# A change to a kernel

A Trainium2 kernel in raw Bass. Each change is traced through the code before it is run; then its result is given, and at the end why.

## The inputs

From the reference program:

~~~python
D_MODEL = 2048
BATCH = 1
SEQ = 256
DEPTH = 1
HEAD_DIM = 128
D_MIX = D_MODEL
N_MIX_HEADS = D_MIX // HEAD_DIM
N_GMLP_GROUPS = N_MIX_HEADS // 4
N_RET_HEADS = (N_MIX_HEADS - N_GMLP_GROUPS) // 2
N_MLA_HEADS = N_MIX_HEADS - N_GMLP_GROUPS - N_RET_HEADS
RET_WIDTH = N_RET_HEADS * HEAD_DIM
MLA_WIDTH = N_MLA_HEADS * HEAD_DIM
GMLP_WIDTH = N_GMLP_GROUPS * HEAD_DIM
Q_LORA_RANK = D_MODEL // 4
KV_LORA_RANK = 512
QK_NOPE_DIM = 128
QK_ROPE_DIM = 64
V_HEAD_DIM = HEAD_DIM
QK_HEAD_DIM = QK_NOPE_DIM + QK_ROPE_DIM
CHUNK = 128
BLOCK_Q = 128
D_FF = ((8 * D_MODEL // 3 + 255) // 256) * 256
ROPE_BASE = 10000.0
EPS = 1e-6
IN_SIZES = [RET_WIDTH, RET_WIDTH, RET_WIDTH, RET_WIDTH,
            Q_LORA_RANK, KV_LORA_RANK, QK_ROPE_DIM,
            GMLP_WIDTH, GMLP_WIDTH]
IN_SPLITS = [int(s) for s in np.cumsum(IN_SIZES)[:-1]]
D_IN = int(sum(IN_SIZES))
kernel_name = "hybrid_retention_mla_gmlp_swiglu"
_drawn_inputs = setup_inputs
def setup_inputs(seed: int = 0) -> dict:
    key = jax.random.key(seed)
    ks = jax.random.split(key, 20)
    f32 = jnp.float32
    def w(k, shape, fan_in):
        return jax.random.normal(k, shape, f32) * (fan_in ** -0.5)
    def gain(k, shape):
        return 1.0 + 0.02 * jax.random.normal(k, shape, f32)
    L = DEPTH
    tri = jnp.tril(jnp.ones((CHUNK, CHUNK), f32))
    w_s = jax.random.normal(ks[10], (L, N_GMLP_GROUPS, CHUNK, CHUNK), f32) * (CHUNK ** -0.5) * tri
    return {
        "x": jax.random.normal(ks[0], (BATCH, SEQ, D_MODEL), f32),
        "positions": jnp.broadcast_to(jnp.arange(SEQ, dtype=jnp.int32), (BATCH, SEQ)),
        "attn_norm": gain(ks[1], (L, D_MODEL)),
        "w_in": w(ks[2], (L, D_MODEL, D_IN), D_MODEL),
        "mla_q_norm": gain(ks[3], (L, Q_LORA_RANK)),
        "w_uq": w(ks[4], (L, Q_LORA_RANK, N_MLA_HEADS * QK_HEAD_DIM), Q_LORA_RANK),
        "mla_kv_norm": gain(ks[5], (L, KV_LORA_RANK)),
        "w_ukv": w(ks[6], (L, KV_LORA_RANK, N_MLA_HEADS * (QK_NOPE_DIM + V_HEAD_DIM)), KV_LORA_RANK),
        "gmlp_v_norm": gain(ks[7], (L, GMLP_WIDTH)),
        "gmlp_w_s": w_s,
        "gmlp_b_s": 1.0 + 0.02 * jax.random.normal(ks[11], (L, N_GMLP_GROUPS, CHUNK), f32),
        "mix_norm": gain(ks[12], (L, D_MIX)),
        "w_out": w(ks[13], (L, D_MIX, D_MODEL), D_MIX),
        "ffn_norm": gain(ks[14], (L, D_MODEL)),
        "w_gate": w(ks[15], (L, D_MODEL, D_FF), D_MODEL),
        "w_up": w(ks[16], (L, D_MODEL, D_FF), D_MODEL),
        "w_down": w(ks[17], (L, D_FF, D_MODEL), D_FF),
        "final_norm": gain(ks[18], (D_MODEL,)),
    }
def setup_inputs(seed=0):
    import zlib
    import numpy as np
    out = dict(_drawn_inputs(seed))
    spreads = {}
    factors = {'mla_q_norm': 6.444,
     'mla_kv_norm': 4.258,
     'gmlp_v_norm': 8.0,
     'gmlp_b_s': 8.0,
     'mix_norm': 4.099,
     'ffn_norm': 4.75,
     'final_norm': 2.828}
    for name, (base, spread) in spreads.items():
        noise = np.random.default_rng([zlib.crc32(name.encode()), seed]).standard_normal(out[name].shape)
        drawn = base * np.exp(spread * noise) if base else spread * noise
        out[name] = __import__('jax').numpy.asarray(drawn.astype(out[name].dtype))
    for name, factor in factors.items():
        out[name] = (out[name] * factor).astype(out[name].dtype)
    return out
~~~

## The kernel

This version passes the check below. Parts that the changes do not touch are left out, as marked.

~~~python
from contextlib import ExitStack
import numpy as np
import concourse.bass as bass
from concourse import mybir
F32 = mybir.dt.float32
F32R = mybir.dt.float32r
I32 = mybir.dt.int32
ACT = mybir.ActivationFunctionType
ALU = mybir.AluOpType
AX = mybir.AxisListType
P = 128
TOK = 2
D = 2048
KT = D // P
COLS = 512
KC = 4
RING = 4
AHEAD = 3
RH, MH, GH = 6, 6, 4
QK = 192
PE_W = 64
D_FF = 5632
FS = D_FF // COLS
HKT = D_FF // P
EPS = 1e-6
G_ATTN, G_Q, G_KV, G_MIX, G_FFN, G_BS, G_ROWS = 0, 16, 20, 24, 40, 56, 60
C0 = 24
UQ0 = 36
UKV0 = 39
G0 = 42
O0 = 50
FF0 = 66
FB = KT // 2
DN0 = FF0 + FS * FB
N_CHUNKS = DN0 + HKT
SUMS = (0, 2, 4)
NS = len(SUMS)
ACT_OUT = 768
C_BASE, GU_BASE, GV_BASE = 3072, 4160, 4672
C_W = [512, 288, 288]
OUT_ORDER = [(0, 0), (1, 0), (0, 1), (1, 1), (0, 2), (1, 2), (0, 3), (1, 3)] + [
    (s, g) for s in (2, 3) for g in range(4)]
READERS = {"rt": "a", "rs": "v", "ro": "a", "cq": "av", "ck": "av", "pt": "a",
           "ms": "v", "ptr": "a", "mo": "a", "gs": "v", "yt": "av", "xt2": "av", "xs2": "a"}
UNITS = {}
X_PIECES = [(0, 2), (2, 4), (4, 8), (8, 12), (12, 16)]
def put(step, *units):
    UNITS.setdefault(step, []).extend(units)
# ... lines 49 to 55 left out
put(38, ("yt", 0))
put(39, ("yt", 1), ("yt", 2))
put(40, ("pt", 0), ("pt", 1))
MS0 = 42
for _s in range(MS0, MS0 + MH + 2):
    for _kind, _lag in (("mo", 2), ("ptr", 1), ("ms", 0)):
        if 0 <= _s - MS0 - _lag < MH:
            put(_s, (_kind, _s - MS0 - _lag))
put(49, ("gs", 0))
put(50, ("gs", 1))
put(51, ("yt", 3), ("yt", 4), ("yt", 5))
put(54, ("yt", 6), ("yt", 7))
for _step, _pairs in ((58, (0, 1)), (59, (2, 3)), (62, (4, 5)), (FF0, (6, 7))):
    put(_step, *(("xs2" if _pair in SUMS else "xt2", _pair) for _pair in _pairs))
XS_SPLIT = {59: 0, 60: 1, 63: 2}
MID = 51
ORDER = [u for s in sorted(UNITS) for u in UNITS[s]]
INDEX = {u: n for n, u in enumerate(ORDER)}
def read_by(engine, n):
    return sum(engine in READERS[u[0]] for u in ORDER[:n + 1])
def build(nc, t):
    with ExitStack() as ctx:
        base = (nc.sbuf_base + 31) // 32 * 32
        def at(name, offset, shape, dt=F32):
            return nc.alloc_sbuf_tensor_at(name, [P, *shape], dt, offset=base + offset)
        def sem(name):
            return ctx.enter_context(nc.semaphore(name))
        K = 1024
        raw = [at(f"raw{i}", 8 * K * i, [KC, COLS]) for i in range(RING)]
        w_lo = [at(f"w_lo{i}", 8 * K * i, [KC, COLS], F32R) for i in range(RING)]
# ... lines 86 to 88 left out
        t_hi = [at(f"t_hi{i}", 80 * K + 8 * K * i, [4, COLS], F32R) for i in range(2)]
        xin = at("xin", 96 * K, [TOK, D])
        xT_hi = at("xT_hi", 112 * K, [KT, 2 * P], F32R)
        xT_lo = at("xT_lo", 128 * K, [KT, 2 * P], F32R)
        xT_raw = at("xT_raw", 128 * K, [KT, 2 * P])
        xp_hi, xp_lo, offset = [], [], 112 * K
        for p in range(FB):
            blocks = [7, P] if p in SUMS else [2, 2 * P]
            size = 4 * blocks[0] * blocks[1]
            xp_hi.append(at(f"xp_hi{p}", offset, blocks, F32R))
            xp_lo.append(at(f"xp_lo{p}", offset + size, blocks, F32R))
            offset += 2 * size
        H0 = 153 * K
        assert offset <= H0
        hid = at("hid", H0, [HKT, 2 * P])
        mix = at("mix", H0 + 44 * K, [4, COLS])
        gate = at("gate", H0 + 52 * K, [TOK, COLS])
        xf = at("xf", H0 + 56 * K, [8, P])
        dx_hi = [at(f"dx_hi{i}", H0 + 56 * K + 2 * K * i, [2 * P], F32R) for i in range(RING)]
        dx_lo = [at(f"dx_lo{i}", H0 + 57 * K + 2 * K * i, [2 * P], F32R) for i in range(RING)]
        yT_hi = at("yT_hi", H0, [KT, 2 * P], F32R)
        yT_lo = at("yT_lo", H0 + 16 * K, [KT, 2 * P], F32R)
        ckT_hi, ckT_lo = at("ckT_hi", H0 + 8 * K, [4, 2 * P], F32R), at("ckT_lo", H0 + 24 * K, [4, 2 * P], F32R)
        cqT_hi, cqT_lo = at("cqT_hi", H0 + 12 * K, [4, 2 * P], F32R), at("cqT_lo", H0 + 28 * K, [4, 2 * P], F32R)
        Z0 = 64 * K
# ... lines 114 to 118 left out
        def qT(h):
            c = 1536 + (h % 3) * 256
            return z_ret[:, h // 3, c:c + 256]
# ... lines 122 to 145 left out
        SG = Z4 + 9 * K + 512
# ... lines 147 to 155 left out
        SM = H0 + 64 * K
# ... lines 157 to 160 left out
        S = at("stats", SM + 1664, [192])
# ... lines 162 to 164 left out
        def stat(n):
            nonlocal st
            st += n
            assert st <= 192
            return S[:, st - n:st]
# ... lines 170 to 173 left out
            def __init__(self, name, n):
                self.ss, self.rms, self.r = stat(n), stat(n), stat(n)
                self.squared = sem(f"{name}_squared")
                self.summed = sem(f"{name}_summed")
                self.rooted = sem(f"{name}_rooted")
                self.ready = sem(f"{name}_rstd")
# ... lines 180 to 183 left out
        ps = ctx.enter_context(nc.psum_tensor("ps", [P, 8, 512], F32))
        bank = [ps[:, i, :] for i in range(8)]
        def unit_bank(u):
            return bank[4 + INDEX[u] % 4]
# ... lines 188 to 191 left out
        chunk_used = sem("chunk_used")
# ... lines 193 to 200 left out
        unit_act, unit_dve = sem("unit_act"), sem("unit_dve")
# ... lines 202 to 207 left out
        ffn_done, gate_set, hid_made = sem("ffn_done"), sem("gate_set"), sem("hid_made")
# ... lines 209 to 223 left out
        ACC_C, ACC_G, ACC_O = 10, 16, 20
        DONE_C, DONE_G, DONE_O = 6, 9, 11
# ... lines 226 to 231 left out
        def width(n):
            if C0 <= n < UQ0:
                return C_W[(n - C0) // 4]
            return 384 if UQ0 <= n < UKV0 else COLS
# ... lines 236 to 238 left out
            def load(n, slot, src):
                sp.wait_ge(chunk_used, n - (RING - 1))
                k, c = src.shape[1], src.shape[2]
                sp.dma_start(raw[slot][:, 0:k, 0:c], src).then_inc(raw_in[slot], 16)
# ... lines 243 to 268 left out
            def load_rows(n, slot, src):
                sp.wait_ge(chunk_used, n - (RING - 1))
                sp.dma_start(raw[slot][:].rearrange("p a b -> p (a b)").unsqueeze(1), src).then_inc(raw_in[slot], 16)
# ... lines 272 to 284 left out
            def then(ins):
                nonlocal step
                step += 1
                ins.then_inc(pool_step, 1)
                pool.wait_ge(pool_step, step)
# ... lines 290 to 320 left out
        def _(act):
            def high(n, k=KC, c=COLS):
                act.wait_ge(raw_in[n % 4], 16 * (n // 4 + 1))
                nc.scalar.activation(w_hi[n % 4][:, 0:k, 0:c], raw[n % 4][:, 0:k, 0:c], ACT.Copy).then_inc(hi_ready, 1)
            def high_at(i, body, n, k=KC):
                act.wait_ge(raw_in[n % 4], i * (4 * body) + 16 * (n // 4 + 1))
                nc.scalar.activation(w_hi[n % 4][:, 0:k, :], raw[n % 4][:, 0:k, :], ACT.Copy).then_inc(hi_ready, 1)
            def unit(u):
                act.wait_ge(unit_filled, INDEX[u] + 1)
                return unit_bank(u)
            def split_hi(u, dst, gain):
                b, kt = unit(u), 2 * u[1]
                for k in (kt, kt + 1):
                    ins = nc.scalar.activation(dst[:, k, :], b[:, (k - kt) * 256:(k - kt + 1) * 256], ACT.Copy,
                                               scale=gcols[:, gain + k:gain + k + 1])
                ins.then_inc(unit_act, 1)
            def root(norm, n, width):
                act.wait_ge(norm.summed, n)
                nc.scalar.activation(norm.rms, norm.ss, ACT.Sqrt, bias=eps, scale=1.0 / width).then_inc(norm.rooted, 1)
            def sum_squares(norm, n, out, in_, accum):
                if n:
                    act.wait_ge(norm.summed, n)
                nc.scalar.activation(out, in_, ACT.Square, accum_out=accum).then_inc(norm.summed, 1)
# ... lines 344 to 346 left out
            def split_x_hi(piece):
                k0, k1 = X_PIECES[piece]
                act.wait_ge(xT_in[k0 // 4], 16)
                for k in range(k0, k1):
                    ins = nc.scalar.activation(xT_hi[:, k, :], xT_raw[:, k, :], ACT.Copy,
                                               scale=gcols[:, G_ATTN + k:G_ATTN + k + 1])
                ins.then_inc(xT_hi_made, 1)
            def high_half(n, half, landed, made):
                act.wait_ge(landed, 16)
                nc.scalar.activation(w_hi[n][:, half:half + 2, :], raw[n][:, half:half + 2, :], ACT.Copy).then_inc(made, 1)
# ... lines 357 to 364 left out
            def evacuate(n, count, dsts, func=ACT.Copy, scale=None, banks=0, out=acc_free):
                act.wait_ge(acc_done, count + 1)
                for b, dst in enumerate(dsts):
                    if b:
                        act.wait_ge(chunk_used, n + 1)
                    nc.scalar.activation(dst, bank[banks + b][:, 0:dst.shape[-1]], func, scale=scale[:, b:b + 1]).then_inc(out, 1)
# ... lines 371 to 478 left out
            def split_pair_hi(u, b):
                pair = u[1]
                for j in range(2):
                    k = 2 * pair + j
                    ins = nc.scalar.activation(xp_hi[pair][:, j, :], b[:, j * 256:(j + 1) * 256], ACT.Copy,
                                               scale=gcols[:, G_FFN + k:G_FFN + k + 1])
                ins.then_inc(unit_act, 1)
            def fill_sums(u, b):
                pair, s = u[1], SUMS.index(u[1])
                if s:
                    act.wait_ge(xs_made, s)
                for j, blocks in ((0, xf[:, 0:2, :]), (1, xf[:, 2:4, :])):
                    k = 2 * pair + j
                    ins = nc.scalar.activation(blocks, b[:, j * 256:(j + 1) * 256].rearrange("p (t c) -> p t c", t=2),
                                               ACT.Copy, scale=gcols[:, G_FFN + k:G_FFN + k + 1])
                    if j == 0:
                        ins.then_inc(xs_filled, 1)
                ins.then_inc(unit_act, 1)
            def prep_hi(i, q):
                slot, p = (FF0 + q) % 4, q % FB
                act.wait_ge(raw_in[slot], i * (4 * FB) + 16 * ((FF0 + q) // 4 + 1))
                if p not in SUMS:
                    nc.scalar.activation(w_hi[slot][:], raw[slot][:], ACT.Copy).then_inc(hi_ready, 1)
                    return
                s, done = SUMS.index(p), SUMS.index(p) + NS * (q // FB)
                nc.scalar.activation(w_hi[slot][:, 1:4, :], raw[slot][:, 1:4, :], ACT.Copy).then_inc(hi_ready, 1)
                act.wait_ge(sum_step, i * (3 * NS) + 3 * (done + 1))
                nc.scalar.activation(t_hi[s % 2][:], t_sum[s % 2][:], ACT.Copy).then_inc(tops_hi, 1)
            x2_step = {55 + 1: 0, 57: 1, 61: 2, 65: 3}
            for n in range(G0, FF0):
# ... lines 509 to 519 left out
                if n in XS_SPLIT:
                    s = XS_SPLIT[n]
                    act.wait_ge(xs_sum, 3 * s + 3)
                    nc.scalar.activation(xp_hi[SUMS[s]][:], xf[:, 1:8, :], ACT.Copy).then_inc(xs_hi, 1)
                for u in UNITS.get(n, []):
                    kind, h = u
# ... lines 526 to 530 left out
                    elif kind == "ptr":
                        nc.scalar.activation(pT[:], unit(u)[:, 0:384], ACT.Copy).then_inc(unit_act, 1)
                    elif kind == "mo":
                        o = unit(u)
                        act.wait_ge(inverted, h + 1)
                        for b in range(TOK):
                            ins = nc.scalar.activation(y_mla[:, b, h * P:(h + 1) * P], o[:, b * P:(b + 1) * P], ACT.Copy,
                                                       scale=rinv[:, 2 * (h % 3) + b:2 * (h % 3) + b + 1])
                        ins.then_inc(unit_act, 1)
                    elif kind == "yt":
                        split_hi(u, yT_hi, G_MIX)
# ... lines 542 to 551 left out
                if n == G0 + 7:
                    act.wait_ge(unit_act, read_by("a", INDEX[("mo", MH - 1)]))
                    nc.scalar.activation(sq_mla, y_mla[:], ACT.Square).then_inc(nmla.squared, 1)
                if n == O0 + 1:
# ... lines 556 to 566 left out
            def keep_hidden(i, k):
                for u in range(2):
                    act.wait_ge(turned, i * 2 + (u - 1))
                    nc.scalar.activation(hid[:, bass.ds(i * 4 + (2 * u - 4), 2), :].rearrange("p a b -> p (a b)"),
                                         bank[3], ACT.Copy).then_inc(hid_kept, 1)
            def down_hi(i, k):
                n = DN0 + k
                act.wait_ge(raw_in[n % 4], i * 16 + 16 * (n // 4 + 1))
                nc.scalar.activation(w_hi[n % 4][:], raw[n % 4][:], ACT.Copy).then_inc(hi_ready, 1)
                act.wait_ge(hid_kept, 2 * FS if k >= HKT - 4 else 2 * FS - 2)
                nc.scalar.activation(dx_hi[k % 4][:], hid[:, bass.ds(i * 4 + k, 1), :].rearrange("p a b -> p (a b)"),
                                     ACT.Copy).then_inc(dx_split, 1)
            def ffn(i, first=False, last=False):
                for p in range(FB):
                    if p == 0 and first:
                        for u in UNITS[FF0]:
                            act.wait_ge(unit_filled, INDEX[u] + 1)
                            split_pair_hi(u, bank[3])
                    elif p == 0:
                        keep_hidden(i, p)
                    if p == 4:
                        act.wait_ge(mix_done, i * 2 + 1)
                        if not first:
                            act.wait_ge(mixed, i * 2)
                        nc.scalar.activation(mix[:, 0, :], bank[4], ACT.Copy).then_inc(mix_first, 1)
                    if p == FB - 1:
                        if first:
                            act.wait_ge(nx2.ready, 1)
                        for b in range(TOK):
                            act.wait_ge(ffn_done, i * 3 + (2 * b + 1))
                            nc.scalar.activation(gate[:, b, :], bank[b], ACT.Silu,
                                                 scale=nx2.r[:, b:b + 1]).then_inc(gate_set, 1)
                    if last and p + AHEAD >= FB:
                        down_hi(0, p + AHEAD - FB)
                    else:
                        prep_hi(i, p + AHEAD)
                    if first and p == 0:
                        root(nx2, 1, D)
            ffn(0, first=True)
            with act.Fori(1, FS - 1) as i:
                ffn(i)
            ffn(FS - 1, last=True)
            for k in range(4):
                if k == 0:
                    keep_hidden(FS, k)
                    act.wait_ge(chunk_used, DN0)
                    act.dma_start(fnorm[:], t["final_norm"].partition_broadcast(P)).then_inc(fnorm_in, 16)
                down_hi(0, k + AHEAD)
# ... lines 615 to 619 left out
            for b in range(TOK):
# ... lines 621 to 631 left out
                cols = xin[:, b, 0:ACT_OUT]
                nc.scalar.activation(cols, cols, ACT.Copy, scale=nx3.r[:, b:b + 1]).then_inc(scaled_act, 1)
                act.wait_ge(scaled_act, b + 1)
                act.dma_start(out_v[:, b, 0:ACT_OUT], cols).then_inc(out_done, 16)
        @block.vector
        def _(dve):
            step = 0
            def then(ins):
                nonlocal step
                step += 1
                ins.then_inc(dve_step, 1)
                dve.wait_ge(dve_step, step)
            def low(n, k=KC, c=COLS):
                dve.wait_ge(hi_ready, n + 1)
                nc.vector.tensor_tensor(w_lo[n % 4][:, 0:k, 0:c], raw[n % 4][:, 0:k, 0:c],
                                        w_hi[n % 4][:, 0:k, 0:c].bitcast(F32), ALU.subtract).then_inc(lo_ready, 1)
            def low_at(i, body, n, k=KC):
                dve.wait_ge(hi_ready, i * body + (n + 1))
                nc.vector.tensor_tensor(w_lo[n % 4][:, 0:k, :], raw[n % 4][:, 0:k, :],
                                        w_hi[n % 4][:, 0:k, :].bitcast(F32), ALU.subtract).then_inc(lo_ready, 1)
            def filled(u):
                dve.wait_ge(unit_filled, INDEX[u] + 1)
                return unit_bank(u)
            def split_lo(u, dst, hi, gain):
                b, kt = filled(u), 2 * u[1]
                dve.wait_ge(unit_act, read_by("a", INDEX[u]))
                for k in (kt, kt + 1):
                    ins = nc.vector.scalar_tensor_tensor(
                        out=dst[:, k, :], in0=b[:, (k - kt) * 256:(k - kt + 1) * 256],
                        scalar=gcols[:, gain + k:gain + k + 1], in1=hi[:, k, :].bitcast(F32),
                        op0=ALU.mult, op1=ALU.subtract)
                ins.then_inc(unit_dve, 1)
            def sum_heads(norm, squares_of, heads):
                dve.wait_ge(norm.squared, 1)
                nc.vector.tensor_reduce(norm.ss.rearrange("p (t h) -> p t h", t=TOK),
                                        squares_of.rearrange("p t (h d) -> p t h d", h=heads),
                                        AX.X, ALU.add).then_inc(norm.summed, 1)
            def invert(norm):
                dve.wait_ge(norm.rooted, 1)
                nc.vector.reciprocal(norm.r, norm.rms).then_inc(norm.ready, 1)
                dve.wait_ge(norm.ready, 1)
            def scale_heads(norm, y, heads):
                v = y.rearrange("p t (h d) -> p t h d", h=heads)
                r = norm.r.rearrange("p (t h) -> p t h", t=TOK).unsqueeze(3).to_broadcast([P, TOK, heads, P])
                return nc.vector.tensor_tensor(v, v, r, ALU.mult)
            nc.vector.memset(warm[:], 0.0).then_inc(warm_set, 1)
            nc.vector.memset(eps, EPS).then_inc(eps_set, 1)
            def split_x_lo(piece):
                k0, k1 = X_PIECES[piece]
                dve.wait_ge(xT_hi_made, piece + 1)
                for k in range(k0, k1):
                    ins = nc.vector.scalar_tensor_tensor(
                        out=xT_lo[:, k, :], in0=xT_raw[:, k, :], scalar=gcols[:, G_ATTN + k:G_ATTN + k + 1],
                        in1=xT_hi[:, k, :].bitcast(F32), op0=ALU.mult, op1=ALU.subtract)
                ins.then_inc(xT_made, 1)
            def low_half(n, half, hi, made):
                dve.wait_ge(hi, n + 1)
                nc.vector.tensor_tensor(w_lo[n][:, half:half + 2, :], raw[n][:, half:half + 2, :],
                                        w_hi[n][:, half:half + 2, :].bitcast(F32), ALU.subtract).then_inc(made, 1)
# ... lines 691 to 775 left out
            def split_pair_lo(u, b):
                pair = u[1]
                dve.wait_ge(unit_act, read_by("a", INDEX[u]))
                for j in range(2):
                    k = 2 * pair + j
                    ins = nc.vector.scalar_tensor_tensor(
                        out=xp_lo[pair][:, j, :], in0=b[:, j * 256:(j + 1) * 256],
                        scalar=gcols[:, G_FFN + k:G_FFN + k + 1], in1=xp_hi[pair][:, j, :].bitcast(F32),
                        op0=ALU.mult, op1=ALU.subtract)
                ins.then_inc(unit_dve, 1)
            def add_sums(u):
                s = SUMS.index(u[1])
                dve.wait_ge(unit_act, read_by("a", INDEX[u]))
                a21, a11, a12, a22 = (xf[:, j, :] for j in range(4))
                s1, n2, s3, s4 = (xf[:, j, :] for j in range(4, 8))
                nc.vector.tensor_tensor(s1, a22, a21, ALU.subtract).then_inc(xs_sum, 1)
                nc.vector.tensor_tensor(s3, a11, a21, ALU.subtract)
                dve.wait_ge(xs_sum, 3 * s + 1)
                nc.vector.tensor_tensor(n2, s1, a11, ALU.add).then_inc(xs_sum, 1)
                dve.wait_ge(xs_sum, 3 * s + 2)
                nc.vector.tensor_tensor(s4, a12, n2, ALU.subtract).then_inc(xs_sum, 1)
            def split_sums(s):
                dve.wait_ge(xs_hi, s + 1)
                nc.vector.tensor_tensor(xp_lo[SUMS[s]][:], xf[:, 1:8, :], xp_hi[SUMS[s]][:].bitcast(F32),
                                        ALU.subtract).then_inc(xs_made, 1)
            def prep_lo(i, q):
                n, slot, p = FF0 + q, (FF0 + q) % 4, q % FB
                if p not in SUMS:
                    dve.wait_ge(hi_ready, i * FB + (n + 1))
                    nc.vector.tensor_tensor(w_lo[slot][:], raw[slot][:], w_hi[slot][:].bitcast(F32),
                                            ALU.subtract).then_inc(lo_ready, 1)
                    return
                s, done = SUMS.index(p) % 2, SUMS.index(p) + NS * (q // FB)
                t1, t3, t2, t4 = (t_sum[s][:, j, :] for j in range(4))
                b12, b22, b21 = raw[slot][:, 0, :], raw[slot][:, 2, :], raw[slot][:, 3, :]
                dve.wait_ge(raw_in[slot], i * (4 * FB) + 16 * (n // 4 + 1))
                nc.vector.tensor_tensor(t_sum[s][:, 0:2, :], raw[slot][:, 1:3, :],
                                        b12.unsqueeze(1).to_broadcast([P, 2, COLS]), ALU.add).then_inc(sum_step, 1)
                dve.wait_ge(sum_step, i * (3 * NS) + (3 * done + 1))
                nc.vector.tensor_tensor(t2, t1, b22, ALU.add).then_inc(sum_step, 1)
                dve.wait_ge(sum_step, i * (3 * NS) + (3 * done + 2))
                nc.vector.tensor_tensor(t4, t2, b21, ALU.add).then_inc(sum_step, 1)
                dve.wait_ge(sum_step, i * (3 * NS) + (3 * done + 3))
                dve.wait_ge(hi_ready, i * FB + (n + 1))
                nc.vector.tensor_tensor(w_lo[slot][:, 1:4, :], raw[slot][:, 1:4, :], w_hi[slot][:, 1:4, :].bitcast(F32),
                                        ALU.subtract)
                dve.wait_ge(tops_hi, i * NS + (done + 1))
                nc.vector.tensor_tensor(t_lo[s][:], t_sum[s][:], t_hi[s][:].bitcast(F32),
                                        ALU.subtract).then_inc(lo_ready, 1)
            out_step = {56: 0, 57: 1, 61: 2, 65: 3}
            for n in range(G0, FF0):
                if n in out_step:
                    s = out_step[n]
                    dve.wait_ge(acc_done, DONE_O + s + 1)
                    for b in range(TOK):
                        if b:
                            dve.wait_ge(chunk_used, n + 1)
                        cols = xin[:, b, s * COLS:(s + 1) * COLS]
                        nc.vector.tensor_tensor(cols, bank[2 * (s % 2) + b][:], cols, ALU.add).then_inc(acc_free, 1)
                if n == O0:
                    invert(nmla)
# ... lines 837 to 847 left out
                for u in UNITS.get(n, []):
                    kind, h = u
                    if kind == "ms":
# ... lines 851 to 854 left out
                        ins = nc.vector.tensor_tensor(probs[:, P:3 * P].rearrange("p (a c) -> p a c", a=2),
                                                      b[:, P:3 * P].rearrange("p (a c) -> p a c", a=2),
                                                      causal[:].unsqueeze(1).to_broadcast([P, 2, P]), ALU.add)
                        ins.then_inc(unit_dve, 1)
                        dve.wait_ge(unit_dve, read_by("v", INDEX[u]))
                        nc.vector.tensor_reduce(smax[:, 1:2], probs[:, 0:256], AX.X, ALU.max)
                        then(nc.vector.tensor_reduce(smax[:, 0:1], probs[:, 256:384], AX.X, ALU.max))
                        nc.vector.tensor_scalar(nmax, smax, -(QK ** -0.5), None, ALU.mult).then_inc(masked, 1)
                    elif kind == "gs":
# ... lines 864 to 866 left out
                        for j in range(2):
                            g = 2 * h + j
                            cols = z_gu[:, :, g * P:(g + 1) * P]
                            nc.vector.scalar_tensor_tensor(
                                out=cols, in0=b[:, j * 256:(j + 1) * 256].rearrange("p (t c) -> p t c", t=TOK),
                                scalar=gcols[:, G_BS + g:G_BS + g + 1], in1=cols, op0=ALU.add, op1=ALU.mult).then_inc(gm_sum, 1)
                        dve.wait_ge(gm_sum, 2 * h + 2)
                        dve.sem_inc(unit_dve, 1)
# ... lines 875 to 898 left out
            def mix_sums(i):
                u3_u4, v = mix[:, 1:3, :], mix[:, 3, :]
                dve.wait_ge(mix_first, i + 1)
                dve.wait_ge(mix_done, i * 2 + 2)
                nc.vector.tensor_tensor(v, mix[:, 0, :], bank[5], ALU.subtract).then_inc(mix_step, 1)
                dve.wait_ge(mix_step, i * 3 + 1)
                nc.vector.tensor_tensor(u3_u4, ps[:, 6:8, :], v.unsqueeze(1).to_broadcast([P, 2, COLS]),
                                        ALU.add).then_inc(mix_step, 1)
                dve.wait_ge(mix_step, i * 3 + 2)
                nc.vector.tensor_tensor(v, bank[7], mix[:, 1, :], ALU.add).then_inc(mix_step, 1)
            def mix_banks(i):
                for half, op in ((0, ALU.add), (1, ALU.subtract)):
                    if half == 0:
                        dve.wait_ge(part_done, i + 1)
                    else:
                        dve.wait_ge(chunk_used, i * FB + (FF0 + 6))
                        dve.wait_ge(mix_step, i * 3 + 3)
                    banks = ps[:, 2 * half:2 * half + 2, :]
                    nc.vector.tensor_tensor(banks, banks, mix[:, 2 * half:2 * half + 2, :], op).then_inc(mixed, 1)
            def down_lo(i, k):
                n = DN0 + k
                dve.wait_ge(hi_ready, i * 4 + (n + 1))
                nc.vector.tensor_tensor(w_lo[n % 4][:], raw[n % 4][:], w_hi[n % 4][:].bitcast(F32),
                                        ALU.subtract).then_inc(lo_ready, 1)
                dve.wait_ge(dx_split, i * 4 + (k + 1))
                nc.vector.tensor_tensor(dx_lo[k % 4][:], hid[:, bass.ds(i * 4 + k, 1), :].rearrange("p a b -> p (a b)"),
                                        dx_hi[k % 4][:].bitcast(F32), ALU.subtract).then_inc(dx_made, 1)
            def ffn(i, first=False, last=False):
                for p in range(FB):
                    if p == 0 and first:
                        for u in UNITS[FF0]:
                            dve.wait_ge(unit_filled, INDEX[u] + 1)
                            split_pair_lo(u, bank[3])
                    if p == 4:
                        mix_sums(i)
                    if p == 5:
                        mix_banks(i)
                    if p == FB - 1:
                        for b in range(TOK):
                            dve.wait_ge(gate_set, i * 2 + (b + 1))
                            if b == 0:
                                dve.wait_ge(ffn_done, i * 3 + 2)
                            else:
                                dve.wait_ge(chunk_used, i * FB + (FF0 + FB))
                            nc.vector.scalar_tensor_tensor(out=gate[:, b, :], in0=bank[2 + b],
                                                           scalar=nx2.r[:, b:b + 1], in1=gate[:, b, :],
                                                           op0=ALU.mult, op1=ALU.mult).then_inc(hid_made, 1)
                    if last and p + AHEAD >= FB:
                        down_lo(0, p + AHEAD - FB)
                    else:
                        prep_lo(i, p + AHEAD)
                    if first and p == 0:
                        dve.wait_ge(nx2.squared, 8)
                        nc.vector.tensor_reduce(nx2.ss, ss_x2.rearrange("p (t s) -> p t s", t=TOK), AX.X,
# ... lines 953 to 958 left out
            def add_residual(b):
                for c in range(4):
                    if b + c < 4:
                        dve.wait_ge(res_done, 4 * b + c + 1)
                    else:
                        dve.wait_ge(chunk_used, DN0 + 4)
                    out = bank[4 - 4 * b + c]
                    nc.vector.tensor_tensor(out, out, xin[:, b, c * COLS:(c + 1) * COLS], ALU.add).then_inc(res_added, 1)
# ... lines 967 to 976 left out
            for b in range(TOK):
                for c in range(4):
# ... lines 979 to 982 left out
                    cols = slice(c * COLS, (c + 1) * COLS)
                    nc.vector.tensor_tensor(xin[:, b, cols], bank[4 - 4 * b + c], fnorm[:, cols], ALU.mult).then_inc(gained, 1)
                dve.wait_ge(nx3.rooted, b + 1)
                nc.vector.reciprocal(nx3.r[:, b:b + 1], nx3.rms[:, b:b + 1]).then_inc(nx3.ready, 1)
                dve.wait_ge(nx3.ready, b + 1)
                dve.wait_ge(gained, 4 * b + 4)
                cols = xin[:, b, ACT_OUT:D]
                nc.vector.tensor_scalar(cols, cols, nx3.r[:, b:b + 1], None, ALU.mult).then_inc(scaled_dve, 1)
        @block.tensor
        def _(pe_):
            def product(out, hi, lo, w_h, w_l, start, stop):
                nc.tensor.matmul(out, hi, w_h, start=start, stop=False)
                nc.tensor.matmul(out, hi, w_l, start=False, stop=False)
                return nc.tensor.matmul(out, lo, w_h, start=False, stop=stop)
            def rows(n, b, src_hi, src_lo, kts, banks, start, stop, width=COLS, first=0):
                cols = slice(b * P, (b + 1) * P)
                for j, k in enumerate(kts):
                    mm = product(bank[banks + b][:, 0:width], src_hi[:, k, cols], src_lo[:, k, cols],
                                 w_hi[n % 4][:, first + j, 0:width], w_lo[n % 4][:, first + j, 0:width],
                                 start and j == 0, stop and j == len(kts) - 1)
                return mm
            def chunk(n, src_hi, src_lo, kts, banks, start, stop, width=COLS, free=None, i=0, body=0, done=None):
                pe_.wait_ge(lo_ready, i * body + (n + 1))
                for b in range(TOK):
                    if start and free is not None:
                        pe_.wait_ge(free[0], free[1] + b)
                    mm = rows(n, b, src_hi, src_lo, kts, banks, start, stop, width)
                    if b == 0 and stop:
                        mm.then_inc(done or acc_done, 1)
                    if b == 0 and n == MID:
                        run_units(n)
                mm.then_inc(chunk_used, 1)
            def begin(u):
                prev = INDEX[u] - 4
                if prev >= 0:
                    for engine, counter in (("a", unit_act), ("v", unit_dve)):
                        if read_by(engine, prev):
                            pe_.wait_ge(counter, read_by(engine, prev))
                return unit_bank(u)
            def after(counter, engine, u):
                pe_.wait_ge(counter, read_by(engine, INDEX[u]))
            def turn(out, in_):
                return nc.tensor.transpose(out, in_, ident[:])
            def turn_tiles(b, src, kt):
                for k in range(2):
                    for tb in range(TOK):
                        mm = turn(b[:, k * 256 + tb * P:k * 256 + (tb + 1) * P], src[:, tb, (kt + k) * P:(kt + k + 1) * P])
                return mm
# ... lines 1031 to 1102 left out
            def turn_x2(b, u):
                if u[0] == "xt2":
                    return turn_tiles(b, xin, 2 * u[1])
                for j, (k, tb) in enumerate(((0, 1), (0, 0), (1, 0), (1, 1))):
                    kt = 2 * u[1] + k
                    mm = turn(b[:, j * P:(j + 1) * P], xin[:, tb, kt * P:(kt + 1) * P])
                return mm
            def run_units(step):
                for u in UNITS.get(step, []):
                    run_unit(u)
            def keep_warm(count):
                for _ in range(count):
                    nc.tensor.matmul(bank[4][:], warm[:, 0:P], warm[:], start=True, stop=True)
            pe_.wait_ge(warm_set, 1)
            keep_warm(24)
            for n in range(2):
                for half, made in ((0, half_lo), (2, lo_ready)):
                    pe_.wait_ge(xT_made, (1, 2, 3, 3)[2 * n + half // 2])
                    pe_.wait_ge(made, n + 1)
                    for b in range(TOK):
                        mm = rows(n, b, xT_hi, xT_lo, range(4 * n + half, 4 * n + half + 2), 2, n + half == 0, False,
                                  first=half)
                mm.then_inc(chunk_used, 1)
            for n in range(2, 4):
                pe_.wait_ge(xT_made, n + 2)
# ... lines 1128 to 1140 left out
            for n in range(UQ0, G0):
# ... lines 1142 to 1162 left out
                for b in range(TOK):
                    toks = slice(b * P, (b + 1) * P)
                    for k in range(4):
                        parts = [m[:, k, 0:2 * head_w].rearrange("p (h c) -> p h c", h=2)[:, :, off:off + rest] for m in (hi, lo)]
                        mm = product(bank[b0 + 1][:, b * 2 * rest:(b + 1) * 2 * rest], s_hi[:, k, toks], s_lo[:, k, toks],
                                     parts[0], parts[1], k == 0, k == 3)
                mm.then_inc(chunk_used, 1)
                run_units(n)
            for n in range(G0, O0):
# ... lines 1172 to 1176 left out
            for n in range(O0, FF0):
# ... lines 1178 to 1181 left out
                if n != MID:
                    run_units(n)
            def group(out, x_hi, x_lo, w_h, w_l, start, stop, resumed=False):
                n = 3 * len(x_hi)
                for j in range(len(x_hi)):
                    for m, (x, wt) in enumerate(((x_hi[j], w_h[j]), (x_hi[j], w_l[j]), (x_lo[j], w_h[j]))):
                        mm = nc.tensor.matmul(out, x, wt, start=start and j + m == 0, stop=stop and 3 * j + m == n - 1,
                                              skip_group_check=resumed)
                return mm
            def hidden_turn(i, u):
                if u == 0:
                    pe_.wait_ge(hid_made, i * 2)
                else:
                    pe_.wait_ge(hid_kept, i * 2 - 1)
                turn_tiles(bank[3], gate, 2 * u).then_inc(turned, 1)
            def late_unit(j):
                u = UNITS[FF0][j]
                if j == 0:
                    pe_.wait_ge(acc_free, ACC_O + 8)
                else:
                    pe_.wait_ge(unit_dve, read_by("v", INDEX[UNITS[FF0][0]]))
                turn_x2(bank[3], u).then_inc(unit_filled, 1)
            def sums_chunk(i, p, first):
                slot, s = (FF0 + p) % 4, SUMS.index(p)
                start, stop = s == 0, s == NS - 1
                bare = {"b11": 1, "b22": 2, "b21": 3}
                tops = {"t1": 0, "t3": 1, "t2": 2, "t4": 3}
                if first:
                    pe_.wait_ge(xs_made, s + 1)
                if start:
                    if first:
                        after(unit_act, "a", ("xt2", 5))
                        after(unit_dve, "v", ("xt2", 5))
                    else:
                        pe_.wait_ge(mix_step, i * 3)
                for out, x, right in ((4, 0, "b11"), (5, 4, "t2"), (7, 3, "t1"), (6, 5, "t3"),
                                      (0, 1, "b21"), (2, 6, "b22"), (1, 2, "t4")):
                    if start and out < 3:
                        if first:
                            pe_.wait_ge(acc_free, ACC_O + 5 + out)
                        elif out == 2:
                            pe_.wait_ge(hid_made, i * 2 - 1)
                        else:
                            pe_.wait_ge(gate_set, i * 2 - (1 if out == 0 else 0))
                    if right in bare:
                        j, hi, lo = bare[right], w_hi[slot], w_lo[slot]
                    else:
                        j, hi, lo = tops[right], t_hi[s % 2], t_lo[s % 2]
                    mm = group(bank[out], [xp_hi[p][:, x, :]], [xp_lo[p][:, x, :]], [hi[:, j, :]], [lo[:, j, :]],
                               start, stop and out >= 4)
                    if stop and out in (4, 6):
                        mm.then_inc(mix_done, 1)
                mm.then_inc(chunk_used, 1)
            def plain_chunk(i, p, first):
                slot = (FF0 + p) % 4
                if first:
                    after(unit_dve, "v", ("xt2", p))
                sides = ((0, 0), (1, 0), (0, 1), (1, 1)) if p in (5, 6) else ((0, 0), (0, 1), (1, 0), (1, 1))
                for g, (b, up) in enumerate(sides):
                    if p == 1 and g == 1:
                        late_unit(1) if first else hidden_turn(i, 1)
                    if p == 1 and g == 3:
                        if first:
                            after(unit_dve, "v", UNITS[FF0][1])
                        else:
                            pe_.wait_ge(hid_kept, i * 2)
                    if p == 6 and g % 2 == 0:
                        pe_.wait_ge(mixed, i * 2 + (g // 2 + 1))
                    toks = slice(b * P, (b + 1) * P)
                    cols = (1, 3) if not up else (0, 2)
                    mm = group(bank[2 * up + b], [xp_hi[p][:, j, toks] for j in range(2)],
                               [xp_lo[p][:, j, toks] for j in range(2)], [w_hi[slot][:, j, :] for j in cols],
                               [w_lo[slot][:, j, :] for j in cols], p == 1 and g == 3, p in (5, FB - 1), resumed=p > 5)
                    if p == 5 and g == 1:
                        mm.then_inc(part_done, 1)
                    if p == FB - 1 and g < 3:
                        mm.then_inc(ffn_done, 1)
                mm.then_inc(chunk_used, 1)
            def ffn(i, first=False):
                for p in range(FB):
                    pe_.wait_ge(lo_ready, i * FB + (FF0 + p + 1))
                    if p in SUMS:
                        sums_chunk(i, p, first)
                    else:
                        plain_chunk(i, p, first)
                    if p == 0:
                        late_unit(0) if first else hidden_turn(i, 0)
            ffn(0, first=True)
            with pe_.Fori(1, FS) as i:
                ffn(i)
            def down_group(k, b, c, start=False, stop=False, resumed=True):
                slot, toks = (DN0 + k) % 4, slice(b * P, (b + 1) * P)
                return group(bank[4 - 4 * b + c], [dx_hi[k % 4][:, toks]], [dx_lo[k % 4][:, toks]],
                             [w_hi[slot][:, c, :]], [w_lo[slot][:, c, :]], start, stop, resumed)
            def down_ready(i, k):
                pe_.wait_ge(lo_ready, i * 4 + (DN0 + k + 1))
                pe_.wait_ge(dx_made, i * 4 + (k + 1))
# ... lines 1279 to 1290 left out
            for k in range(2):
                down_group(k, 1, 3, start=k == 0, resumed=False).then_inc(chunk_used, 1)
            for k in range(2, 4):
                down_ready(0, k)
                for b in range(TOK):
                    for c in range(4):
# ... lines 1297 to 1299 left out
                        if k == b + 2 and b + c < 4:
                            mm.then_inc(res_done, 1)
                mm.then_inc(chunk_used, 1)
            with pe_.Fori(1, HKT // 4 - 1) as i:
                for k in range(4):
                    down_ready(i, k)
                    for b in range(TOK):
                        for c in range(4):
                            if k == 0 and b == 1:
                                pe_.wait_ge(res_added, 4 + c + 1)
                            mm = down_group(k, b, c)
                    mm.then_inc(chunk_used, 1)
            early = range(HKT - 4, HKT - 1)
            for k in early:
# ... lines 1314 to 1339 left out
def gate_up_blocks(gate, up):
    halves = [np.asarray(m)[0].reshape(FB, 2, P, FS, COLS) for m in (up, gate)]
    return np.stack(halves, 4).transpose(3, 0, 2, 1, 4, 5).reshape(FS * FB * P, 4 * COLS)
_INS = ["x", "positions", "w_in", "w_uq", "w_ukv", "gmlp_v_norm", "w_out", "w_down", "final_norm"]
_GAINS = ["attn_norm", "mla_q_norm", "mla_kv_norm", "mix_norm", "ffn_norm", "gmlp_b_s"]
def kernel(**inputs):
# ... lines 1346 to 1356 left out
    for name, a in [(n, inputs[n]) for n in _INS] + list(laid.items()) + list(consts().items()):
        a = np.ascontiguousarray(a)
        arrays[f"in_{name}"] = a
        t[name] = nc.dram_tensor(f"in_{name}", a.shape, mybir.dt.from_np(a.dtype), kind="ExternalInput").ap()
    t["out"] = nc.dram_tensor("out_0", (1, TOK * P, D), F32, kind="ExternalOutput").ap()
# ... lines 1362 to 1365 left out
~~~

## The check

Each version is built for the chip and then run in the instruction-level simulator with its race detector on. The run must end, and the outputs must be finite and agree with the reference within bounds. A version can fail by a data race, a semaphore race, a deadlock, NaN or inf, wrong values, a read of memory that it has not written, or a refusal by the build. The simulator fills memory that was never written with NaN and refuses most reads of bytes that still belong to an earlier tile. The race detector takes semaphore waits and drains, with what follows from them, as order. Queue order serves between TensorE's matmuls and transposes, except in the row-tile case below; on another engine it does not order a compute instruction's write after an earlier compute instruction's read, whatever the distance. It also counts as data races, when nothing orders them, two engines on one PSUM bank and 32-partition quadrant, reads included; two matmuls from different row tiles of one tiling mode into one bank and quadrant; and two Pool instructions in which different Q7 cores both read or both write the same 16 partitions, the cores being counted from each operand's start partition. A wait on an engine's compute instruction covers its earlier compute instructions. Most reads of SBUF or PSUM bytes last written under another tensor's name are refused, padding included.

## Change 1, to the kernel above

~~~diff
--- before.py
+++ after.py
@@ -33,7 +33,7 @@
 FB = KT // 2
 DN0 = FF0 + FS * FB
 N_CHUNKS = DN0 + HKT
-SUMS = (0, 2, 4)
+SUMS = (0, 2, 4, 5)
 NS = len(SUMS)
 ACT_OUT = 768
 C_BASE, GU_BASE, GV_BASE = 3072, 4160, 4672
@@ -67,7 +67,7 @@
 put(54, ("yt", 6), ("yt", 7))
 for _step, _pairs in ((58, (0, 1)), (59, (2, 3)), (62, (4, 5)), (FF0, (6, 7))):
     put(_step, *(("xs2" if _pair in SUMS else "xt2", _pair) for _pair in _pairs))
-XS_SPLIT = {59: 0, 60: 1, 63: 2}
+XS_SPLIT = {59: 0, 60: 1, 63: 2, 64: 3}
 MID = 51
 ORDER = [u for s in sorted(UNITS) for u in UNITS[s]]
 INDEX = {u: n for n, u in enumerate(ORDER)}
@@ -98,7 +98,7 @@
             xp_hi.append(at(f"xp_hi{p}", offset, blocks, F32R))
             xp_lo.append(at(f"xp_lo{p}", offset + size, blocks, F32R))
             offset += 2 * size
-        H0 = 153 * K
+        H0 = 156 * K
         assert offset <= H0
         hid = at("hid", H0, [HKT, 2 * P])
         mix = at("mix", H0 + 44 * K, [4, COLS])
@@ -584,7 +584,7 @@
                             split_pair_hi(u, bank[3])
                     elif p == 0:
                         keep_hidden(i, p)
-                    if p == 4:
+                    if p == SUMS[-1]:
                         act.wait_ge(mix_done, i * 2 + 1)
                         if not first:
                             act.wait_ge(mixed, i * 2)
@@ -593,7 +593,7 @@
                         if first:
                             act.wait_ge(nx2.ready, 1)
                         for b in range(TOK):
-                            act.wait_ge(ffn_done, i * 3 + (2 * b + 1))
+                            act.wait_ge(ffn_done, i * 3 + (b + 1))
                             nc.scalar.activation(gate[:, b, :], bank[b], ACT.Silu,
                                                  scale=nx2.r[:, b:b + 1]).then_inc(gate_set, 1)
                     if last and p + AHEAD >= FB:
@@ -809,6 +809,8 @@
                 t1, t3, t2, t4 = (t_sum[s][:, j, :] for j in range(4))
                 b12, b22, b21 = raw[slot][:, 0, :], raw[slot][:, 2, :], raw[slot][:, 3, :]
                 dve.wait_ge(raw_in[slot], i * (4 * FB) + 16 * (n // 4 + 1))
+                if p == SUMS[-1]:
+                    dve.wait_ge(chunk_used, i * FB + (FF0 + SUMS[1] + 1))
                 nc.vector.tensor_tensor(t_sum[s][:, 0:2, :], raw[slot][:, 1:3, :],
                                         b12.unsqueeze(1).to_broadcast([P, 2, COLS]), ALU.add).then_inc(sum_step, 1)
                 dve.wait_ge(sum_step, i * (3 * NS) + (3 * done + 1))
@@ -911,7 +913,7 @@
                     if half == 0:
                         dve.wait_ge(part_done, i + 1)
                     else:
-                        dve.wait_ge(chunk_used, i * FB + (FF0 + 6))
+                        dve.wait_ge(chunk_used, i * FB + (FF0 + 7))
                         dve.wait_ge(mix_step, i * 3 + 3)
                     banks = ps[:, 2 * half:2 * half + 2, :]
                     nc.vector.tensor_tensor(banks, banks, mix[:, 2 * half:2 * half + 2, :], op).then_inc(mixed, 1)
@@ -929,15 +931,15 @@
                         for u in UNITS[FF0]:
                             dve.wait_ge(unit_filled, INDEX[u] + 1)
                             split_pair_lo(u, bank[3])
-                    if p == 4:
+                    if p == SUMS[-1]:
                         mix_sums(i)
-                    if p == 5:
+                    if p == SUMS[-1] + 1:
                         mix_banks(i)
                     if p == FB - 1:
                         for b in range(TOK):
                             dve.wait_ge(gate_set, i * 2 + (b + 1))
                             if b == 0:
-                                dve.wait_ge(ffn_done, i * 3 + 2)
+                                dve.wait_ge(ffn_done, i * 3 + 3)
                             else:
                                 dve.wait_ge(chunk_used, i * FB + (FF0 + FB))
                             nc.vector.scalar_tensor_tensor(out=gate[:, b, :], in0=bank[2 + b],
@@ -1210,8 +1212,8 @@
                     pe_.wait_ge(xs_made, s + 1)
                 if start:
                     if first:
-                        after(unit_act, "a", ("xt2", 5))
-                        after(unit_dve, "v", ("xt2", 5))
+                        after(unit_act, "a", ("xs2", 5))
+                        after(unit_dve, "v", ("xt2", 3))
                     else:
                         pe_.wait_ge(mix_step, i * 3)
                 for out, x, right in ((4, 0, "b11"), (5, 4, "t2"), (7, 3, "t1"), (6, 5, "t3"),
@@ -1236,7 +1238,7 @@
                 slot = (FF0 + p) % 4
                 if first:
                     after(unit_dve, "v", ("xt2", p))
-                sides = ((0, 0), (1, 0), (0, 1), (1, 1)) if p in (5, 6) else ((0, 0), (0, 1), (1, 0), (1, 1))
+                sides = ((0, 0), (1, 0), (0, 1), (1, 1)) if p > SUMS[-1] else ((0, 0), (0, 1), (1, 0), (1, 1))
                 for g, (b, up) in enumerate(sides):
                     if p == 1 and g == 1:
                         late_unit(1) if first else hidden_turn(i, 1)
@@ -1245,14 +1247,14 @@
                             after(unit_dve, "v", UNITS[FF0][1])
                         else:
                             pe_.wait_ge(hid_kept, i * 2)
-                    if p == 6 and g % 2 == 0:
+                    if p == SUMS[-1] + 2 and g % 2 == 0:
                         pe_.wait_ge(mixed, i * 2 + (g // 2 + 1))
                     toks = slice(b * P, (b + 1) * P)
                     cols = (1, 3) if not up else (0, 2)
                     mm = group(bank[2 * up + b], [xp_hi[p][:, j, toks] for j in range(2)],
                                [xp_lo[p][:, j, toks] for j in range(2)], [w_hi[slot][:, j, :] for j in cols],
-                               [w_lo[slot][:, j, :] for j in cols], p == 1 and g == 3, p in (5, FB - 1), resumed=p > 5)
-                    if p == 5 and g == 1:
+                               [w_lo[slot][:, j, :] for j in cols], p == 1 and g == 3, p > SUMS[-1], resumed=p == SUMS[-1] + 2)
+                    if p == SUMS[-1] + 1 and g == 1:
                         mm.then_inc(part_done, 1)
                     if p == FB - 1 and g < 3:
                         mm.then_inc(ffn_done, 1)
~~~

### Trace

1. The diff, hunk by hunk.
   - `SUMS` becomes (0, 2, 4, 5) and NS becomes 4, so unit ("xt2", 5) becomes ("xs2", 5). This touches xf, the xp tiles, and the counts of xs_*, tops_hi and sum_step.
   - `XS_SPLIT` gains 64: 3.
   - `H0` goes from 153 K to 156 K, which moves everything based on it.
   - ACT: mix_first moves from p = 4 to p = 5, and the gate waits on ffn_done change from 1, 3 to 1, 2.
   - DVE `prep_lo`: a new chunk_used wait at p = 5, for t_sum[1] and t_lo[1].
   - `mix_banks`: the second half waits for chunk FF0+6 to finish (count FF0+7).
   - DVE ffn: mix_sums at p = 5, mix_banks at p = 6, and the bank 2 read waits for ffn_done 3.
   - PE `sums_chunk`: the first-body waits name ("xs2", 5) and ("xt2", 3).
   - PE `plain_chunk`: the side order, the mixed waits, stop, resumed and part_done are re-keyed to SUMS[-1].

2. Space. A sums pair takes 2·4·7·128 = 7168 bytes and a plain pair 2·4·2·256 = 4096. Four of each give 28672 + 16384 = 45056 = 44 K. From 112 K the end is exactly 156 K, so `assert offset <= H0` holds. The stats tile ends at 159744 + 65536 + 1664 + 768 = 227712 bytes past base. The active partition is 229376 bytes, so 1664 bytes remain before base is counted. The value of sbuf_base and the allocator's exact limit are not printed, and neither are lines 157-160 and 162-164. No overflow can be shown from what is printed.

3. Unit layout. With the new SUMS, the `put` loop gives step 58 xs2 0 and xt2 1, step 59 xs2 2 and xt2 3, step 62 xs2 4 and xs2 5, and step FF0 = 66 xt2 6 and 7. The `SUMS.index` values are 0→0, 2→1, 4→2, 5→3. For the first time one step holds two sums units. Both use the single scratch `xf`: `fill_sums` writes blocks 0..3 and `add_sums` writes blocks 4..7. Is each refill of xf ordered behind the reads of the previous contents, and can that order be satisfied?

4. The guard in `fill_sums` is `if s: act.wait_ge(xs_made, s)`. xs_made is raised once per `split_sums(s)` on DVE, after `dve.wait_ge(xs_hi, s + 1)`. xs_hi is raised by ACT in the step loop under `if n in XS_SPLIT`, after `act.wait_ge(xs_sum, 3 * s + 3)`. That block stands ahead of `for u in UNITS.get(n, [])` in the same trip.

5. First trips on ACT.
   - n = 58: fill s = 0, no wait.
   - n = 59: the split block for s = 0 waits for xs_sum 3 and raises xs_hi to 1. Then fill s = 1 waits for xs_made 1. DVE can reach split_sums(0) because xs_hi is 1, so this is satisfiable.
   - n = 60: split s = 1, xs_hi 2.
   - n = 62: no XS_SPLIT entry. The first unit xs2 4 has s = 2 and waits for xs_made 2, which DVE gives since xs_hi is 2. It fills xf and raises unit_act.
   - All of this is consistent.

6. The second unit of n = 62 is ("xs2", 5), with s = 3. ACT executes `act.wait_ge(xs_made, 3)`. The third increment of xs_made comes from split_sums(2), which needs xs_hi ≥ 3. The third increment of xs_hi is the activation for s = 2, and `XS_SPLIT` places it at n = 63 on ACT, behind the wait that ACT is standing on. ACT's program cannot reach it.

7. Could another instruction supply xs_hi 3 or xs_made 3? The only printed increments are the two just named. The split activation reads `xf[:, 1:8, :]` for SUMS[s] and is keyed by step. Entry 63: 2 is unchanged and there is no entry for 62. The branch that calls `fill_sums` for xs2 lies in unprinted lines 542 to 551, but the unit loop stands inside the `n` loop and takes the units of UNITS[n]. DVE makes progress independently: `add_sums` for xs2 4 can bring xs_sum to 9. That is exactly what ACT would need at n = 63, but it does not release n = 62. PE transposes xs2 5 into its own unit bank and raises unit_filled, which does not touch xs_hi either. The cycle is ACT (xs_made 3) → DVE split_sums(2) (xs_hi 3) → ACT at n = 63.

8. Remaining places: t_sum slots. Index % 2 gives p = 0→0, 2→1, 4→0, 5→1. For q = 4 the raw slot reload waits on chunk_used, which covers chunk 0. For q = 5 the ring only covers chunk 1, while t[1] is read by chunk 2. The new wait for chunk_used i·8 + FF0 + 3 covers chunk 2. ACT's t_hi[1] write follows sum_step, which follows that wait. For the next body's p = 2 (q = 10), the ring reload covers q = 6, past chunk 5. No overwrite is found here.

9. Ffn counts. At p = 7 `sides` is (0,0), (1,0), (0,1), (1,1), meaning banks 0, 1, 2, 3. ffn_done reaches 1, 2, 3 with banks 0, 1, 2. ACT needs banks 0 and 1 (1, 2) and DVE needs bank 2 (3), so the new constants match. part_done at p = 6, g = 1 covers banks 0 and 1. DVE's update of banks 2 and 3 waits for chunk_used FF0+7, the end of p = 6. PE's p = 7 waits for mixed 1 at g = 0 and 2 at g = 2, before banks 0 and 2. mix_done comes from p = 5 (s = 3, stop), where outputs 4 and 6 raise it, and ACT and DVE read at p = 5. lo_ready for p = 5 was issued at body position 2, so nothing circular arises there.

10. Unit banks at the first ffn. Units 4 apart share a bank among 4..7. The last four before FF0 are xs2 2, xt2 3, xs2 4 and xs2 5. The ACT count for xs2 5 covers every earlier ACT reader, and xt2 3 is the last DVE reader once xs2 is read by "a" only. The renamed waits are right, and ("xt2", 5) would no longer be an INDEX key.

11. Weighing. The ffn rewiring holds together, and the SBUF total appears to fit but cannot be closed. The fault met first is at step 62: two sums units in one step share xf, and the second waits for a split that ACT issues one step later. It does not depend on timing, since every schedule reaches that wait. The guard also keeps xf from being overwritten, so no race or wrong value is reached before it. The forecast is a deadlock of ACT and DVE, with PE then held at `xs_made`.

Verdict before the run: it deadlocks (chance of passing: 4 in 100).

### Result

The version deadlocked.

~~~text
DeadlockException: Deadlock detected!
simulate(): machine quiescent with 21 timeline(s) still parked — deadlock:
  core 0 I-1687: parked on SemWait { wait: SyncWait { sync_type: semaphore, id: 166, ant_name: Some("unit_act"), wait_mode: sem_ge_imm, wait_value: Some(44), wait_reg: None }, receive_overhead_ns: 7 }
  core 0 I-4121: parked on SemWait { wait: SyncWait { sync_type: semaphore, id: 146, ant_name: Some("lo_ready"), wait_mode: sem_ge_imm, wait_value: Some(67), wait_reg: None }, receive_overhead_ns: 12 }
  core 0 I-4946: parked on SemWait { wait: SyncWait { sync_type: semaphore, id: 96, ant_name: Some("barrier_Pool_Activation_PE_DVE_SP_gather"), wait_mode: sem_ge_imm, wait_value: Some(4), wait_reg: None }, receive_overhead_ns: 8 }
  core 0 I-4958: parked on SemWait { wait: SyncWait { sync_type: semaphore, id: 147, ant_name: Some("chunk_used"), wait_mode: sem_ge_reg, wait_value: None, wait_reg: Some("SP_tmp_321") }, receive_overhead_ns: 0 }
  core 0 I-938: parked on SemWait { wait: SyncWait { sync_type: semaphore, id: 174, ant_name: Some("xs_made"), wait_mode: sem_ge_imm, wait_value: Some(3), wait_reg: None }, receive_overhead_ns: 8 }
[cut]
~~~

## Trying a fix

Step 6 found it. I-938 on xs_made 3 is ACT in fill_sums for ("xs2", 5). unit_act 44 is likely DVE in add_sums, and lo_ready 67 is PE at chunk FF0. The message is cut. That unit must follow ACT's split 2, at step 63.

~~~diff
--- before.py
+++ after.py
@@ -66,5 +66,5 @@
 put(51, ("yt", 3), ("yt", 4), ("yt", 5))
 put(54, ("yt", 6), ("yt", 7))
-for _step, _pairs in ((58, (0, 1)), (59, (2, 3)), (62, (4, 5)), (FF0, (6, 7))):
+for _step, _pairs in ((58, (0, 1)), (59, (2, 3)), (62, (4,)), (63, (5,)), (FF0, (6, 7))):
     put(_step, *(("xs2" if _pair in SUMS else "xt2", _pair) for _pair in _pairs))
 XS_SPLIT = {59: 0, 60: 1, 63: 2, 64: 3}
~~~

At trip 63 ACT raises xs_hi to 3 before the units, so xs_made 3 can arrive, as xs_made 1 does at trip 59; split 3 at 64 follows the new fill. ORDER, INDEX and unit banks stay unchanged. The placement of DVE's splits and of the first prep calls is unprinted. The deadlock may also have hidden an overlap from the larger H0 or a fault in the down projection's left-out starts, but the printed counts hold. Chance of passing: 80 in 100.

The patched version passed the check.

The run confirms that with pair 5 at step 63 every wait is met and the outputs agree; the patched version was not run on a chip. The patch cures the order and keeps the guard on `xf` and all four sums pairs. It gives up only the sharing of step 62. The run does not prove each ffn hunk alone. That DVE places `split_sums` ahead of its units was a guess at left-out lines, marked as unprinted.

## Why change 1 failed

The deciding rule is in the code: an engine cannot pass a wait whose increment depends on its own later instruction. Before the change each step held at most one sums unit, and ACT's split of the previous one came in an earlier trip or ahead of the units in the same trip. The Trainium skill's page "Debugging Trainium Hangs" lists unsatisfiable semaphore waits as a cause of hangs, so a chip would hang too (not run).

The trace in hindsight. Step 6 decided it, and it holds.

Step 11 is false in "with PE then held at `xs_made`". PE meets its `lo_ready` wait first, ahead of `sums_chunk`, and the message shows that wait parked.

Step 7 holds as a chain of dependencies. It does not name where DVE parks, which is likely earlier, in `add_sums` of pair 5: that needs the `unit_act` increment that ACT withholds.

The 156 K layout and the ffn counts recount correctly. The open SBUF doubt of step 2 is settled, since the program was built and the patched version passed. The placement of `split_sums` and the dispatch to `fill_sums` rested on left-out lines.

To carry over. When a change adds or moves a user of a scratch buffer, follow that user's guard back to its increment and check that no link of it is issued later on the waiting engine.
